# A change to a kernel

A Trainium2 kernel in Tile. Each change is traced through the code before it is run; then its result is given, and at the end why.

## The inputs

From the reference program:

~~~python
D_MODEL = 2048
BATCH = 1
SEQ = 256
DEPTH = 1
GRID_W = 64
HEAD_DIM = 128
N_Q_HEADS = 16
N_KV_HEADS = 4
Q_BLOCK = 128
ROPE_THETA = 10000.0
ROPE_AXIS_DIM = HEAD_DIM // 2
HGRN_HEADS = D_MODEL // 128
HGRN_EXPAND = 128
HGRN_HEAD_V = D_MODEL // HGRN_HEADS
HGRN_CHUNK = 64
D_FF = 4 * D_MODEL
PLE_DIM = 256
EPS = 1e-6
ATTN_Q = N_Q_HEADS * HEAD_DIM
ATTN_KV = N_KV_HEADS * HEAD_DIM
HGRN_K = HGRN_HEADS * HGRN_EXPAND
HGRN_V = HGRN_HEADS * HGRN_HEAD_V
IN_SPLITS = (ATTN_Q, ATTN_KV, ATTN_KV, HGRN_K, HGRN_K, HGRN_K, HGRN_V, HGRN_V, D_MODEL, D_MODEL)
D_IN = ATTN_Q + 2 * ATTN_KV + 3 * HGRN_K + 2 * HGRN_V + 2 * D_MODEL
kernel_name = "hybrid_gqa_axialrope_hgrn2_bidir_gated_merge"
_drawn_inputs = setup_inputs
def setup_inputs(seed: int = 0) -> dict:
    key = jax.random.key(seed)
    ks = jax.random.split(key, 20)
    f32 = jnp.float32
    nrm = lambda k, shape, scale: jax.random.normal(k, shape, f32) * scale
    gain = lambda k, shape: 1.0 + 0.05 * jax.random.normal(k, shape, f32)
    return {
        "x": jax.random.normal(ks[0], (BATCH, SEQ, D_MODEL), f32),
        "p": jax.random.normal(ks[1], (DEPTH, BATCH, SEQ, PLE_DIM), f32),
        "g_mix": gain(ks[2], (DEPTH, D_MODEL)),
        "w_in": nrm(ks[3], (DEPTH, D_MODEL, D_IN), D_MODEL ** -0.5),
        "g_q": gain(ks[4], (DEPTH, HEAD_DIM)),
        "g_k": gain(ks[5], (DEPTH, HEAD_DIM)),
        "w_o_attn": nrm(ks[6], (DEPTH, ATTN_Q, D_MODEL), ATTN_Q ** -0.5),
        "hgrn_lb": nrm(ks[7], (DEPTH + 1, 2, HGRN_K), 0.5),
        "g_hgrn": gain(ks[8], (DEPTH, HGRN_HEAD_V)),
        "w_o_hgrn": nrm(ks[9], (DEPTH, HGRN_V, D_MODEL), HGRN_V ** -0.5),
        "w_out": nrm(ks[10], (DEPTH, D_MODEL, D_MODEL), D_MODEL ** -0.5),
        "g_mlp": gain(ks[11], (DEPTH, D_MODEL)),
        "w_up": nrm(ks[12], (DEPTH, D_MODEL, D_FF), D_MODEL ** -0.5),
        "w_down": nrm(ks[13], (DEPTH, D_FF, D_MODEL), D_FF ** -0.5),
        "g_ple": gain(ks[14], (DEPTH, D_MODEL)),
        "w_ple_gate": nrm(ks[15], (DEPTH, D_MODEL, D_MODEL), D_MODEL ** -0.5),
        "w_ple": nrm(ks[16], (DEPTH, PLE_DIM, D_MODEL), PLE_DIM ** -0.5),
        "g_final": gain(ks[17], (D_MODEL,)),
    }
def setup_inputs(seed=0):
    import zlib
    import numpy as np
    out = dict(_drawn_inputs(seed))
    spreads = {}
    factors = {'g_q': 8.0, 'g_k': 8.0, 'hgrn_lb': 3.826, 'g_hgrn': 3.318, 'g_ple': 26.018}
    for name, (base, spread) in spreads.items():
        noise = np.random.default_rng([zlib.crc32(name.encode()), seed]).standard_normal(out[name].shape)
        drawn = base * np.exp(spread * noise) if base else spread * noise
        out[name] = __import__('jax').numpy.asarray(drawn.astype(out[name].dtype))
    for name, factor in factors.items():
        out[name] = (out[name] * factor).astype(out[name].dtype)
    return out
~~~

## The kernel

This version passes the check below.

~~~python
import numpy as np
import concourse.bass as bass
from concourse import mybir
F32 = mybir.dt.float32
F32R = mybir.dt.float32r
U8 = mybir.dt.uint8
AF = mybir.ActivationFunctionType
ALU = mybir.AluOpType
AX = mybir.AxisListType
PSUM = bass.MemoryType.PSUM
P = 128
D = 2048
S = 256
KT = D // P
NT = S // P
HD = 128
EPS = 1e-6
GROUPS = ["k", "v", "q0", "q1", "q2", "q3"] + [f"{c}{j}" for c in "igab" for j in range(4)]
LEVELS = (1, 2, 4, 8, 16, 32, 64)
LOAD_AHEAD = 2
PREP_AHEAD = 1
def build(tc, xT, xtok, pT, gains, gfin_in, ropet, ident_in, masks_in, ghg_in, lb_in,
          w_mov, w_st, w_oa, w_oh, w_out, w_up, w_dn, w_pg, w_ple, out):
    nc = tc.nc
    act, dve, pool, pe, sp = nc.scalar, nc.vector, nc.gpsimd, nc.tensor, nc.sync
    def view(t, off, dims):
        return bass.AP(t.tensor, t.offset + off, [list(t.ap[0])] + [list(d) for d in dims])
    MLP = ("u0", "u1", "d0", "u2", "d1", "u3", "d2", "d3")
    order = []
    def plan(arr, n, j):
        order.extend((arr, j, c) for c in range(n))
    for g in GROUPS[:6]:
        plan("in", 4, GROUPS.index(g))
    for j in range(4):
        for g in "ig":
            plan("in", 4, GROUPS.index(f"{g}{j}"))
        for h in range(4 * j, 4 * j + 4):
            order.extend(("st", 3 * h + a) for a in range(3))
    for j in range(4):
        plan("in", 4, GROUPS.index(f"a{j}"))
        plan("oa", 4, j)
        plan("in", 4, GROUPS.index(f"b{j}"))
        plan("oh", 4, j)
    for j in range(4):
        plan("out", 4, j)
    for step in MLP:
        c = int(step[1])
        if step[0] == "u":
            order.extend(("up", 16 * c + f) for f in range(16))
        else:
            for j in range(4):
                plan("dn", 4, 4 * c + j)
    order += [("ple", 0), ("ple", 1)]
    for j in range(4):
        plan("pg", 4, j)
    aps = {"in": w_mov, "st": w_st, "oa": w_oa, "oh": w_oh, "out": w_out, "up": w_up, "dn": w_dn, "pg": w_pg,
           "ple": w_ple}
    import contextlib
    with contextlib.ExitStack() as es:
        def open_pool(name, bufs=1, **kw):
            st = contextlib.ExitStack()
            p = st.enter_context(tc.tile_pool(name=name, bufs=bufs, **kw))
            return p, st
        cst, st_ = open_pool("cst"); es.enter_context(st_)
        wraw, st_ = open_pool("wraw"); es.enter_context(st_)
        com, st_ = open_pool("com"); es.enter_context(st_)
        big, st_ = open_pool("big", 6); es.enter_context(st_)
        psg, st_ = open_pool("psg", 4, space=PSUM); es.enter_context(st_)
        psm, st_ = open_pool("psm", 4, space=PSUM); es.enter_context(st_)
        cnt = [0]
        def nm(s):
            cnt[0] += 1
            return f"{s}_{cnt[0]}"
        def bigt(dt, shape):
            return big.tile(shape, dt, tag="big", name=nm("big"))
        def gps():
            return psg.tile([P, 512], F32, tag="g", name=nm("g"))
        def mps():
            return psm.tile([P, 512], F32, tag="m", name=nm("m"))
        raws, preps = {}, {}
        pos = [0, 0, 0]
        def load(i):
            key = order[i]
            r = wraw.tile([P, 2048], F32, tag="raw", bufs=3, name=nm("raw"))
            src = aps[key[0]][key[1:]]
            sp.dma_start(r, src)
            raws[i] = r
        def prep_half(i, hf):
            sl = raws[i][:, hf * 1024:(hf + 1) * 1024]
            hi = wraw.tile([P, 1024], F32R, tag="hi", bufs=4, name=nm("hi"))
            lo = wraw.tile([P, 1024], F32R, tag="lo", bufs=4, name=nm("lo"))
            act.activation(hi, sl, AF.Copy)
            dve.tensor_tensor(lo, sl, hi, ALU.subtract)
            his, los = preps.setdefault(i, ([], []))
            his.append(hi)
            los.append(lo)
        def prep(i):
            for hf in range(2):
                with tc.high_priority(None if i < 24 else 0):
                    prep_half(i, hf)
            del raws[i]
        def next_w(key):
            i = pos[0]
            assert order[i] == key, (order[i], key)
            while pos[1] < min(len(order), i + 1 + LOAD_AHEAD):
                load(pos[1]); pos[1] += 1
            while pos[2] < min(len(order), i + 1 + PREP_AHEAD):
                prep(pos[2]); pos[2] += 1
            pos[0] += 1
            return preps.pop(i)
        clock = [0.0]
        last_mm = [None]
        woven = []
        def weave(gen):
            woven.append([gen, 0.0])
        def advance(entry):
            try:
                entry[1] = clock[0] + next(entry[0])
            except StopIteration:
                woven.remove(entry)
        def tick(us):
            clock[0] += us
            for entry in woven[:2]:
                if clock[0] >= entry[1]:
                    advance(entry)
                    break
        def flush():
            while woven:
                advance(min(woven, key=lambda en: en[1]))
        def wsl(w, k, n):
            per = 1024 // n
            t = w[k // per]
            o = (k % per) * n
            return t[:, o:o + n]
        def xs(X, k):
            return X[k // 8][:, k % 8]
        def gemm_st(key, X, last=None):
            his, los = next_w(key)
            ps = gps()
            for k in range(KT):
                if k == 12 and last:
                    last()
                x = xs(X, k)
                pe.matmul(ps, wsl(his, k, P), x, start=k == 0, stop=False)
                pe.matmul(ps[:, :S], wsl(los, k, P), x[:, 0, :], start=False, stop=k == KT - 1)
                tick(0.327)
            return ps
        def merge(ps, z):
            act.activation(z, ps[:, S:], AF.Copy)
            dve.tensor_tensor(z, ps[:, :S], z, ALU.add)
            return z
        def gemm_mov(arr, j, X, last=None, stagger=False):
            ps = [gps() for _ in range(NT)]
            def chunk(c, w, ts):
                for a, ws in ((0, w[0]), (1, w[0]), (0, w[1])):
                    for kk in range(4):
                        k = 4 * c + kk
                        for t in ts:
                            last_mm[0] = pe.matmul(ps[t], xs(X, k)[:, a, t * P:(t + 1) * P], wsl(ws, kk, 512),
                                                   start=k == 0 and a == 0 and ws is w[0],
                                                   stop=k == KT - 1 and ws is w[1])
                        tick(0.216 * len(ts))
            for c in range(2 if stagger else 4):
                if c == 3 and last:
                    last()
                chunk(c, next_w((arr, j, c)), range(NT))
            if stagger:
                if last:
                    last()
                ws = [next_w((arr, j, c)) for c in (2, 3)]
                for t in range(NT):
                    for c in (2, 3):
                        chunk(c, ws[c - 2], (t,))
            return ps
        def proj(g, X):
            return gemm_mov("in", GROUPS.index(g), X)
        def to_T(srcs, X, e0, gain=None):
            yield 2.5
            for e in (e0, e0 + 2):
                tp = mps()
                for a in range(2):
                    for t in range(NT):
                        o = (e - e0 + a) * P
                        pe.transpose(tp[:, a * S + t * P:a * S + (t + 1) * P], srcs[t][:, o:o + P], ident)
                if gain is None:
                    dst = X[e // 8][:, e % 8:e % 8 + 2]
                    tv = tp.rearrange("p (e t) -> p e t", e=2)
                    act.activation(dst[:, :, 0, :], tv, AF.Copy)
                    dve.tensor_tensor(dst[:, :, 1, :], tv, dst[:, :, 0, :], ALU.subtract)
                else:
                    for a in range(2):
                        dst, tv, g = xs(X, e + a), tp[:, a * S:(a + 1) * S], gain[:, e + a:e + a + 1]
                        act.activation(dst[:, 0, :], tv, AF.Copy, scale=g)
                        dve.scalar_tensor_tensor(dst[:, 1, :], tv, g, dst[:, 0, :], ALU.mult, ALU.subtract)
                yield 0.5
        def ctile(shape, dt=F32):
            n = nm("c")
            return cst.tile(shape, dt, tag=n, name=n)
        ph1, st1 = open_pool("ph1", side="right")
        def t1(shape, tag, bufs=1, dt=F32):
            return ph1.tile(shape, dt, tag=tag, bufs=bufs, name=nm(tag))
        gn = ctile([P, 4, KT])
        ident = ctile([P, P])
        nhalf = ctile([P, 8])
        masks = ctile([P, len(LEVELS), P], U8)
        ghg = ctile([P, HD])
        lbt = ctile([P, 2, 2, KT])
        ctile([P, 104])
        rp = t1([P, 2, 2 * NT, HD], "qT")
        mkf = t1([P, len(LEVELS), P], "pt")
        xf = bigt(F32, [P, KT, S])
        xg = bigt(F32, [P, KT, S])
        Hx = [bigt(F32R, [P, 8, 2, S]) for _ in range(2)]
        Hm = []
        quarter = lambda X, qd: X[qd // 2][:, 4 * (qd % 2):4 * (qd % 2) + 4]
        def load_x(qd):
            sp.dma_start(xf[:, 4 * qd:4 * qd + 4], xT[:, 4 * qd:4 * qd + 4])
        def split(X, src, qd, part=slice(0, 4)):
            hq = quarter(X, qd)[:, part]
            act.activation(hq[:, :, 0, :], src, AF.Copy)
            dve.tensor_tensor(hq[:, :, 1, :], src, hq[:, :, 0, :], ALU.subtract)
        def scale_x(qd, eng):
            q4 = slice(4 * qd, 4 * qd + 4)
            eng.tensor_tensor(xg[:, q4], xf[:, q4], gn[:, 0, q4].unsqueeze(2).to_broadcast([P, 4, S]), ALU.mult)
            split(Hx, xg[:, q4], qd)
        dve.memset(nhalf, -0.5)
        sp.dma_start(gn, gains)
        raws[0] = wraw.tile([P, 2048], F32, tag="raw", bufs=3, name=nm("raw"))
        for a in range(2):
            k2, w2 = slice(2 * a, 2 * a + 2), slice(1024 * a, 1024 * a + 1024)
            sp.dma_start(xf[:, k2], xT[:, k2])
            sp.dma_start(raws[0][:, w2], w_mov[order[0][1:]][:, w2])
        load_x(1)
        load(1)
        load_x(2)
        load(2)
        load_x(3)
        pos[1] = 3
        for a in range(2):
            k2 = slice(2 * a, 2 * a + 2)
            dve.tensor_tensor(xg[:, k2], xf[:, k2], gn[:, 0, k2].unsqueeze(2).to_broadcast([P, 2, S]), ALU.mult)
            split(Hx, xg[:, k2], 0, k2)
            prep_half(0, a)
        scale_x(1, dve)
        scale_x(2, pool)
        prep(1)
        scale_x(3, pool)
        pos[2] = 2
        def rsq(outt, v, n):
            pool.tensor_tensor(outt, v, nhalf[:, :n], ALU.pow)
        def bcast_r(rt, R):
            ps = mps()
            for t in range(NT):
                pe.matmul(ps[:, t * P:(t + 1) * P], rt[:, t:t + 1].to_broadcast([P, P]), ident,
                          start=True, stop=True)
            dve.tensor_copy(R, ps[:, :S])
        rtok = ctile([P, NT])
        rtok_s = ctile([P, NT])
        xss = ctile([P, NT, 2])
        R0 = t1([P, S], "R0")
        ropeg = t1([P, 2, 2, NT, HD], "ropeg")
        lmx = ctile([P, 2, KT])
        lex = ctile([P, 2, 2, KT])
        lsum = ctile([P, 2, KT])
        low = ctile([P, 2, KT])
        oml = ctile([P, 2, KT])
        have_r = []
        def setup():
            for ap, src in ((ident, ident_in), (rp, ropet), (mkf, masks_in), (ghg, ghg_in), (lbt, lb_in)):
                sp.dma_start(ap, src)
            yield 12.0
            xt = bigt(F32, [P, NT, D])
            for t in range(NT):
                for a in range(2):
                    with tc.issue_after(last_mm[0].ins):
                        xh = xt[:, t, 1024 * a:1024 * a + 1024]
                        sp.dma_start(xh, xtok[t][:, 1024 * a:1024 * a + 1024])
                        act.activation(xh, xh, AF.Square, accum_out=xss[:, t, a:a + 1])
                    yield 2.6
            dve.tensor_tensor(rtok, xss[:, :, 0], xss[:, :, 1], ALU.add)
            dve.tensor_scalar(rtok, rtok, 1.0 / D, EPS, ALU.mult, ALU.add)
            rsq(rtok, rtok, NT)
            dve.tensor_scalar(rtok_s, rtok, HD ** -0.5, None, ALU.mult)
            for w in (1, 0):
                for t in range(NT):
                    for a in range(2):
                        pool.tensor_tensor(ropeg[:, w, a, t], rp[:, 0, NT * a + t], rp[:, 1, 2 * w + a], ALU.mult)
            have_r.append(True)
            yield 20.0
            with tc.issue_after(last_mm[0].ins):
                bcast_r(rtok, R0)
            dve.tensor_copy(masks, mkf)
            Hm.extend(bigt(F32R, [P, 8, 2, S]) for _ in range(2))
            for qd in range(4):
                xq = xg[:, 4 * qd:4 * qd + 4]
                pool.tensor_tensor(xq, xq, R0.unsqueeze(1).to_broadcast([P, 4, S]), ALU.mult)
                split(Hm, xq, qd)
                yield 3.0
            dve.tensor_tensor(lmx, lbt[:, 0], lbt[:, 1], ALU.max)
            dve.tensor_tensor(lex, lbt, lmx.unsqueeze(1).to_broadcast([P, 2, 2, KT]), ALU.subtract)
            act.activation(lex, lex, AF.Exp)
            dve.tensor_tensor(lsum, lex[:, 0], lex[:, 1], ALU.add)
            dve.reciprocal(lsum, lsum)
            dve.tensor_tensor(low, lex[:, 0], lsum, ALU.mult)
            dve.tensor_tensor(oml, lex[:, 1], lsum, ALU.mult)
        def heads_T(ps, w, tag, pause):
            zas = []
            for t in range(NT):
                ss = t1([P, 4], "ss", 2)
                scr = t1([P, HD], "scr", 2)
                for h in range(4):
                    act.activation(scr, ps[t][:, h * HD:(h + 1) * HD], AF.Square,
                                   scale=rtok_s[:, t:t + 1], accum_out=ss[:, h:h + 1])
                rs = t1([P, 4], "rs", 2)
                dve.tensor_scalar(rs, ss, EPS, None, ALU.add)
                rsq(rs, rs, 4)
                dve.tensor_scalar(rs, rs, rtok[:, t:t + 1], None, ALU.mult)
                zn = com.tile([P, 4, HD], F32, tag="ya", bufs=2, name=nm("zn"))
                for h in range(4):
                    act.activation(zn[:, h], ps[t][:, h * HD:(h + 1) * HD], AF.Copy, scale=rs[:, h:h + 1])
                za = t1([P, 4, HD], "za", 2)
                zb = t1([P, 4, HD], "zb", 1)
                cg = ropeg[:, w, 0, t].unsqueeze(1).to_broadcast([P, 4, HD])
                dve.tensor_tensor(za, zn, cg, ALU.mult)
                zs = view(zn, HD // 2, [[HD, 4], [-HD // 2, 2], [1, HD // 2]])
                sg = view(ropeg[:, w, 1, t], 0, [[0, 4], [HD // 2, 2], [1, HD // 2]])
                dve.tensor_tensor(zb.rearrange("p h (a b) -> p h a b", a=2), zs, sg, ALU.mult)
                dve.tensor_tensor(za, za, zb, ALU.add)
                zas.append(za)
            yield pause
            dstT = t1([P, 4, 2, S], tag, 1, F32R)
            for t in range(NT):
                tp = mps()
                for h in range(4):
                    pe.transpose(tp[:, h * P:(h + 1) * P], zas[t][:, h], ident)
                tv = tp.rearrange("p (h t) -> p h t", h=4)
                hi, lo = (dstT[:, :, a, t * P:(t + 1) * P] for a in range(2))
                act.activation(hi, tv, AF.Copy)
                dve.tensor_tensor(lo, tv, hi, ALU.subtract)
                yield 2.0 if t == 0 else 3.0
            return dstT
        kT = None
        def make_kT(ps):
            nonlocal kT
            while not have_r:
                yield 0.5
            kT = yield from heads_T(ps, 1, "kT", 18.0)
        va = t1([P, NT, 2, 512], "va", 1, F32R)
        TERMS = ((0, 0), (1, 0), (0, 1))
        SC = HD ** -0.5
        def attend(j, ps):
            qT = yield from heads_T(ps, 0, "qT", 7.0)
            probs, pts = {}, {}
            for i in range(6):
                if i < 4:
                    sc = mps()
                    for t in range(NT):
                        for n, (a, b) in enumerate(TERMS):
                            pe.matmul(sc[:, t * S:(t + 1) * S], qT[:, i, a, t * P:(t + 1) * P], kT[:, j, b],
                                      start=n == 0, stop=n == 2)
                    mx = t1([P, NT], "mx", 2)
                    dve.tensor_reduce(mx, sc.rearrange("p (t s) -> p t s", t=NT), AX.X, ALU.max)
                    dve.tensor_scalar(mx, mx, -SC, None, ALU.mult)
                    pr = com.tile([P, NT, S], F32, tag="yb", bufs=2, name=nm("pr"))
                    sm = t1([P, NT], "sm", 2)
                    for t in range(NT):
                        act.activation(pr[:, t], sc[:, t * S:(t + 1) * S], AF.Exp, bias=mx[:, t:t + 1], scale=SC,
                                       accum_out=sm[:, t:t + 1])
                    dve.reciprocal(sm, sm)
                    for t in range(NT):
                        dve.tensor_scalar(pr[:, t], pr[:, t], sm[:, t:t + 1], None, ALU.mult)
                    probs[i] = pr
                    yield 1.5
                if 0 <= i - 2 < 4:
                    pt = pts.pop(i - 2)
                    av = mps()
                    for s in range(NT):
                        for n, (a, b) in enumerate(TERMS):
                            pe.matmul(av[:, :S], va[:, s, a, j * HD:(j + 1) * HD], pt[:, s, b],
                                      start=s == n == 0, stop=s == NT - 1 and n == 2)
                    o = xs(OA, 4 * j + i - 2)
                    act.activation(o[:, 0, :], av[:, :S], AF.Copy)
                    dve.tensor_tensor(o[:, 1, :], av[:, :S], o[:, 0, :], ALU.subtract)
                    yield 1.5
                if 0 <= i - 1 < 4:
                    pr = probs.pop(i - 1)
                    tp = mps()
                    for s in range(NT):
                        for t in range(NT):
                            pe.transpose(tp[:, s * S + t * P:s * S + (t + 1) * P], pr[:, t, s * P:(s + 1) * P], ident)
                    pt = t1([P, NT, 2, S], "pt", 1, F32R)
                    tv = tp.rearrange("p (s t) -> p s t", s=NT)
                    act.activation(pt[:, :, 0], tv, AF.Copy)
                    dve.tensor_tensor(pt[:, :, 1], tv, pt[:, :, 0], ALU.subtract)
                    pts[i - 1] = pt
                yield 3.0
        weave(setup())
        ps = proj("k", Hx)
        weave(make_kT(ps))
        ps = proj("v", Hx)
        assert have_r
        for t in range(NT):
            act.activation(va[:, t, 0], ps[t], AF.Copy, scale=rtok[:, t:t + 1])
            dve.scalar_tensor_tensor(va[:, t, 1], ps[t], rtok[:, t:t + 1], va[:, t, 0], ALU.mult, ALU.subtract)
        OA = [bigt(F32R, [P, 8, 2, S]) for _ in range(2)]
        for j in range(4):
            weave(attend(j, proj(f"q{j}", Hx)))
        ps_i0 = proj("i0", Hm)
        flush()
        st1.close()
        ph2, st2 = open_pool("ph2", side="right")
        def t2(shape, tag, bufs=2, dt=F32):
            return ph2.tile(shape, dt, tag=tag, bufs=bufs, name=nm(tag))
        OH = [bigt(F32R, [P, 8, 2, S]) for _ in range(2)]
        def scan_head(h, q, T, vi, gg):
            hh = h % 4
            KK = t2([P, 2, S], "KK")
            dve.tensor_scalar(KK, T, -1.0, 1.0, ALU.mult, ALU.add)
            KS = t2([P, S], "KS", 1)
            pool.tensor_tensor(KS, KK[:, 0], KK[:, 1], ALU.add)
            QQ = t2([P, 2, S], "QQ")
            dve.tensor_tensor(QQ, q.unsqueeze(1).to_broadcast([P, 2, S]), view(T, S, [[-S, 2], [1, S]]), ALU.mult)
            SD = t2([P, NT, P], "SD")
            tiles = lambda ap: ap[:, :S].rearrange("p (t s) -> p t s", t=NT)
            def merged(t, off, L, n):
                return view(t, off, [[2 * L, n], [S + L, 2], [1, L]])
            def keys(L):
                kc = t2([P, S], "kc")
                act.activation(kc.rearrange("p (n a b) -> p n a b", a=2, b=L), merged(KK, 0, L, S // (2 * L)), AF.Copy)
                return kc
            kc = keys(1)
            yield 5.0
            for li, L in enumerate(LEVELS):
                pl = mps()
                for t in range(NT):
                    pe.matmul(pl[:, t * P:(t + 1) * P], kc[:, t * P:(t + 1) * P], merged(QQ, t * P, L, P // (2 * L)),
                              start=True, stop=True)
                nb = S // L
                kv, qv = merged(KK, 0, L, nb // 2), merged(QQ, 0, L, nb // 2)
                dve.tensor_tensor(kv, kv, view(T, 1, [[2, nb // 2], [nb - 1, 2], [0, L]]), ALU.mult)
                if L < 64:
                    kc = keys(2 * L)
                dve.tensor_tensor(qv, qv, view(T, nb + 1, [[2, nb // 2], [-(nb + 1), 2], [0, L]]), ALU.mult)
                if li == 0:
                    act.activation(SD, tiles(pl), AF.Copy)
                else:
                    dve.copy_predicated(SD, masks[:, li].unsqueeze(1).to_broadcast([P, NT, P]), tiles(pl))
                if L < 64:
                    Tn = t2([P, 2, nb // 2], f"T{2 * L}", 1)
                    pool.tensor_tensor(Tn, view(T, 0, [[nb, 2], [2, nb // 2]]),
                                       view(T, 1, [[nb, 2], [2, nb // 2]]), ALU.mult)
                    T = Tn
                if L == 2:
                    pd = mps()
                    for t in range(NT):
                        pe.matmul(pd[:, t * P:(t + 1) * P], KS[:, t * P:(t + 1) * P], q[:, t * P:(t + 1) * P],
                                  start=True, stop=True)
                    dve.copy_predicated(SD, masks[:, 0].unsqueeze(1).to_broadcast([P, NT, P]), tiles(pd))
                yield {1: 3.5, 64: 2.6}.get(L, 2.0)
            px = mps()
            pe.matmul(px[:, P:2 * P], KK[:, 0, 0:P], QQ[:, 1, P:2 * P], start=True, stop=True)
            pe.matmul(px[:, 0:P], KK[:, 1, P:2 * P], QQ[:, 0, 0:P], start=True, stop=True)
            SX = t2([P, NT, P], "SX", 1)
            act.activation(SX, tiles(px), AF.Copy)
            yield 2.0
            po = mps()
            for t in range(NT):
                ov = po[:, t * P:(t + 1) * P]
                pe.matmul(ov, SD[:, t], vi[:, t, hh * P:(hh + 1) * P], start=True, stop=False)
                pe.matmul(ov, SX[:, t], vi[:, 1 - t, hh * P:(hh + 1) * P], start=False, stop=True)
            ss = t2([P, NT], "ss")
            og = t2([P, NT, P], "og", 1)
            for t in range(NT):
                act.activation(og[:, t], po[:, t * P:(t + 1) * P], AF.Square, scale=HD ** -0.5,
                               accum_out=ss[:, t:t + 1])
            dve.tensor_scalar(ss, ss, EPS, None, ALU.add)
            rsq(ss, ss, NT)
            for t in range(NT):
                dve.scalar_tensor_tensor(og[:, t], po[:, t * P:(t + 1) * P], ss[:, t:t + 1],
                                         gg[:, t, hh * P:(hh + 1) * P], ALU.mult, ALU.mult)
            yield 4.0
            tp = mps()
            for t in range(NT):
                pe.transpose(tp[:, t * P:(t + 1) * P], og[:, t], ident)
            o = xs(OH, h)
            act.activation(o[:, 0, :], tp[:, :S], AF.Copy)
            dve.tensor_tensor(o[:, 1, :], tp[:, :S], o[:, 0, :], ALU.subtract)
        for j in range(4):
            ps = proj(f"i{j}", Hm) if j else ps_i0
            vi = t2([P, NT, 512], "vi")
            for t in range(NT):
                act.activation(vi[:, t], ps[t], AF.Copy)
            ps = proj(f"g{j}", Hm)
            gg = t2([P, NT, 512], "gg")
            for t in range(NT):
                act.activation(gg[:, t], ps[t], AF.Sigmoid)
                dve.tensor_tensor(gg[:, t], ps[t], gg[:, t], ALU.mult)
                g4 = gg[:, t].rearrange("p (h v) -> p h v", h=4)
                pool.tensor_tensor(g4, g4, ghg.unsqueeze(1).to_broadcast([P, 4, HD]), ALU.mult)
            for h in range(4 * j, 4 * j + 4):
                ps = gemm_st(("st", 3 * h), Hm)
                q = t2([P, S], "q")
                sg = t2([P, S], "sg")
                merge(ps, q)
                act.activation(sg, q, AF.Sigmoid)
                dve.tensor_tensor(q, q, sg, ALU.mult)
                T = t2([P, 2, S], "T1")
                for d in range(2):
                    ps = gemm_st(("st", 3 * h + 1 + d), Hm)
                    merge(ps, T[:, d])
                    act.activation(T[:, d], T[:, d], AF.Sigmoid)
                    dve.tensor_scalar(T[:, d], T[:, d], oml[:, d, h:h + 1], low[:, d, h:h + 1], ALU.mult, ALU.add)
                weave(scan_head(h, q, T, vi, gg))
        ctok = lambda tag: [com.tile([P, 512], F32, tag=tag, bufs=2, name=nm(tag)) for _ in range(NT)]
        MX = None
        for j in range(4):
            ya, yb = ctok("ya"), ctok("yb")
            ps = proj(f"a{j}", Hm)
            for t in range(NT):
                act.activation(ya[t], ps[t], AF.Sigmoid)
            ps = gemm_mov("oa", j, OA)
            for t in range(NT):
                dve.tensor_tensor(ya[t], ps[t], ya[t], ALU.mult)
            ps = proj(f"b{j}", Hm)
            for t in range(NT):
                act.activation(yb[t], ps[t], AF.Sigmoid)
            if j == 0:
                flush()
                st2.close()
                ph3, st3 = open_pool("ph3", side="right")
                MX = [ph3.tile([P, 8, 2, S], F32R, tag=f"MX{i}", name=nm("MX")) for i in range(2)]
                ph3.tile([P, 120], F32, tag="pad", name=nm("pad"))
            ps = gemm_mov("oh", j, OH)
            for t in range(NT):
                dve.tensor_tensor(yb[t], ps[t], yb[t], ALU.mult)
                dve.tensor_tensor(ya[t], ya[t], yb[t], ALU.add)
            weave(to_T(ya, MX, 4 * j))
        xr = bigt(F32, [P, NT, D])
        for t in range(NT):
            sp.dma_start(xr[:, t], xtok[t])
        H1 = [bigt(F32R, [P, 8, 2, S]) for _ in range(2)]
        rows = lambda j: [xr[:, t, 512 * j:512 * j + 512] for t in range(NT)]
        sums = [ctile([P, NT, 4]) for _ in range(3)]
        rr = [ctile([P, NT]) for _ in range(3)]
        def squares(i, j, t):
            act.activation(junk(), rows(j)[t], AF.Square, accum_out=sums[i][:, t, j:j + 1])
        def row_r(i, ts=slice(0, NT)):
            r = rr[i][:, ts]
            dve.tensor_reduce(r, sums[i][:, ts], AX.X, ALU.add)
            dve.tensor_scalar(r, r, 1.0 / D, EPS, ALU.mult, ALU.add)
            rsq(r, r, ts.stop - ts.start)
        junk = lambda: com.tile([P, 512], F32, tag="yb", bufs=2, name=nm("junk"))
        for j in range(4):
            ps = gemm_mov("out", j, MX, last=flush)
            for t in range(NT):
                dve.tensor_tensor(rows(j)[t], ps[t], rows(j)[t], ALU.add)
                squares(0, j, t)
            weave(to_T(rows(j), H1, 4 * j, gn[:, 1]))
        UA = UB = Hp = t4 = None
        r1s = ctile([P, NT])
        for step in MLP:
            c = int(step[1])
            if step[0] == "u":
                for f in range(16):
                    ps = gemm_st(("up", c * 16 + f), H1, last=flush if c == f == 0 else None)
                    if c == f == 0:
                        st3.close()
                        ph4, st4 = open_pool("ph4", side="right")
                        def t4(shape, tag, bufs=2, dt=F32):
                            return ph4.tile(shape, dt, tag=tag, bufs=bufs, name=nm(tag))
                        row_r(0)
                        dve.tensor_tensor(r1s, rr[0], rr[0], ALU.mult)
                        UA = [bigt(F32R, [P, 8, 2, S]) for _ in range(2)]
                        UB = [t4([P, 8, 2, S], f"UB{i}", 1, F32R) for i in range(2)]
                        t4([P, 120], "pad", 1)
                    r = merge(ps, t4([P, S], "r"))
                    uu = t4([P, S], "uu")
                    dve.scalar_tensor_tensor(uu, r, 0.0, r, ALU.max, ALU.mult)
                    u = xs(UA if c % 2 == 0 else UB, f)
                    act.activation(u[:, 0, :], uu, AF.Copy)
                    dve.tensor_tensor(u[:, 1, :], uu, u[:, 0, :], ALU.subtract)
                continue
            if c == 3:
                Hp = [bigt(F32R, [P, 8, 2, S]) for _ in range(2)]
            for j in range(4):
                ps = gemm_mov("dn", 4 * c + j, UA if c % 2 == 0 else UB)
                for t in range(NT):
                    xj = rows(j)[t]
                    dve.scalar_tensor_tensor(xj, ps[t], r1s[:, t:t + 1], xj, ALU.mult, ALU.add)
                    if c == 3:
                        squares(1, j, t)
                if c == 3:
                    weave(to_T(rows(j), Hp, 4 * j, gn[:, 2]))
        pH = bigt(F32R, [P, 2, 2, S])
        pf = com.tile([P, 2, S], F32, tag="ya", bufs=2, name=nm("pf"))
        gfin = bigt(F32, [P, D])
        sp.dma_start(pf, pT)
        sp.dma_start(gfin, gfin_in)
        act.activation(pH[:, :, 0, :], pf, AF.Copy)
        dve.tensor_tensor(pH[:, :, 1, :], pf, pH[:, :, 0, :], ALU.subtract)
        PP = bigt(F32, [P, NT, D])
        for c in range(2):
            his, los = next_w(("ple", c))
            for j in (2 * c, 2 * c + 1):
                ps = [gps() for _ in range(NT)]
                for a, ws in ((0, his), (1, his), (0, los)):
                    for k in range(2):
                        for t in range(NT):
                            pe.matmul(ps[t], pH[:, k, a, t * P:(t + 1) * P], wsl(ws, 2 * (j % 2) + k, 512),
                                      start=k == 0 and a == 0 and ws is his, stop=k == 1 and ws is los)
                        tick(0.433)
                for t in range(NT):
                    act.activation(PP[:, t, 512 * j:512 * j + 512], ps[t], AF.Copy)
        row_r(1)
        for j in range(4):
            ps = gemm_mov("pg", j, Hp, last=flush, stagger=j == 3)
            for t in range(NT):
                z = com.tile([P, 512], F32, tag="ya", bufs=2, name=nm("z"))
                xj = rows(j)[t]
                act.activation(z, ps[t], AF.Sigmoid, scale=rr[1][:, t:t + 1])
                dve.tensor_tensor(z, z, PP[:, t, 512 * j:512 * j + 512], ALU.mult)
                dve.tensor_tensor(xj, xj, z, ALU.add)
                squares(2, j, t)
                if j < 3:
                    pool.tensor_tensor(xj, xj, gfin[:, 512 * j:512 * j + 512], ALU.mult)
                    continue
                row_r(2, slice(t, t + 1))
                r = rr[2][:, t:t + 1]
                for i in range(4):
                    xi = rows(i)[t]
                    if i == 3:
                        dve.scalar_tensor_tensor(xi, xi, r, gfin[:, 512 * i:512 * i + 512], ALU.mult, ALU.mult)
                    elif i % 2 == 0:
                        dve.tensor_scalar(xi, xi, r, None, ALU.mult)
                    else:
                        act.activation(xi, xi, AF.Copy, scale=r)
                    sp.dma_start(out[t][:, 512 * i:512 * i + 512], xi)
        st4.close()
def _stationary(w, n):
    return np.ascontiguousarray(w.reshape(KT, P, n, P).transpose(2, 1, 0, 3).reshape(n, P, D))
def _moving(w):
    return np.ascontiguousarray(w.reshape(4, 4, P, -1, 512).transpose(3, 0, 2, 1, 4).reshape(-1, 4, P, D))
def _feat(v):
    return np.moveaxis(v.reshape(v.shape[:-1] + (KT, P)), -1, 0)
def kernel(x, p, g_mix, w_in, g_q, g_k, w_o_attn, hgrn_lb, g_hgrn, w_o_hgrn, w_out,
           g_mlp, w_up, w_down, g_ple, w_ple_gate, w_ple, g_final):
    import concourse.bacc as bacc
    import concourse.tile as tile
    from concourse.bass_utils import run_bass_kernel_spmd
    A = lambda a: np.asarray(a)
    x, p, w_in = A(x)[0], A(p)[0, 0], A(w_in)[0]
    perm = np.concatenate([np.r_[0:32], np.r_[64:96], np.r_[32:64], np.r_[96:128]])
    o = 0
    cols = {}
    for name, n in (("q", 2048), ("k", 512), ("v", 512), ("qr", 2048), ("ff", 2048), ("fb", 2048),
                    ("i", 2048), ("g", 2048), ("ga", 2048), ("gr", 2048)):
        cols[name] = w_in[:, o:o + n]
        o += n
    def hperm(w):
        return w.reshape(D, -1, HD)[:, :, perm].reshape(D, -1)
    cols["q"], cols["k"] = hperm(cols["q"]), hperm(cols["k"])
    w_mov = np.concatenate([_moving(cols[c]) for c in ("k", "v", "q", "i", "g", "ga", "gr")])
    sq, sf, sb = (_stationary(cols[c], 16) for c in ("qr", "ff", "fb"))
    w_st = np.stack([sq, sf, sb], 1).reshape(48, P, D)
    w_dn = _moving(A(w_down)[0].reshape(4, D, D).transpose(1, 0, 2).reshape(D, 4 * D))
    w_pl = np.ascontiguousarray(A(w_ple)[0].reshape(2, P, 2, 2, 512).transpose(2, 1, 3, 0, 4).reshape(2, P, D))
    gains = np.stack([_feat(A(g)) for g in (A(g_mix)[0], A(g_mlp)[0], A(g_ple)[0], A(g_final))], 1)
    t = np.arange(S)
    inv = (10000.0 ** (-np.arange(0, 64, 2, dtype=np.float32) / 64)).astype(np.float32)
    ar = (t // 64).astype(np.float32)[:, None] * inv
    ac = (t % 64).astype(np.float32)[:, None] * inv
    ang = np.concatenate([ar, ac], 1).astype(np.float32)
    cos = np.concatenate([np.cos(ang), np.cos(ang)], 1)
    sin = np.concatenate([-np.sin(ang), np.sin(ang)], 1)
    tok = lambda a: a.reshape(NT, P, HD).transpose(1, 0, 2)
    rope = np.zeros((P, 2, 2 * NT, HD), np.float32)
    rope[:, 0, :NT], rope[:, 0, NT:] = tok(cos), tok(sin)
    for w, g in enumerate((A(g_q)[0], A(g_k)[0])):
        rope[:, 1, 2 * w] = g[perm][None]
        rope[:, 1, 2 * w + 1] = np.roll(g[perm], HD // 2)[None]
    ii = np.arange(P)
    masks = np.stack([ii[:, None] == ii[None]] +
                     [(ii[:, None] // (2 * L) == ii[None] // (2 * L)) & (ii[:, None] // L != ii[None] // L)
                      for L in LEVELS[1:]], 1).astype(np.float32)
    feed = {
        "xT": np.ascontiguousarray(x.reshape(S, KT, P).transpose(2, 1, 0)),
        "xtok": np.ascontiguousarray(x.reshape(NT, P, D)),
        "pT": np.ascontiguousarray(p.reshape(S, 2, P).transpose(2, 1, 0)),
        "gains": np.ascontiguousarray(gains),
        "gfin_in": np.ascontiguousarray(np.broadcast_to(A(g_final)[None], (P, D))),
        "ropet": rope,
        "ident_in": np.eye(P, dtype=np.float32),
        "masks_in": masks,
        "ghg_in": np.ascontiguousarray(np.broadcast_to(A(g_hgrn)[0][None], (P, HD))),
        "lb_in": np.ascontiguousarray(_feat(A(hgrn_lb))),
        "w_mov": w_mov,
        "w_st": w_st,
        "w_oa": _moving(A(w_o_attn)[0]),
        "w_oh": _moving(A(w_o_hgrn)[0]),
        "w_out": _moving(A(w_out)[0]),
        "w_up": _stationary(A(w_up)[0], 64),
        "w_dn": w_dn,
        "w_pg": _moving(A(w_ple_gate)[0]),
        "w_ple": w_pl,
    }
    nc = bacc.Bacc("TRN2", target_bir_lowering=False, num_devices=1)
    args = [nc.dram_tensor(n, a.shape, mybir.dt.from_np(a.dtype), kind="ExternalInput").ap() for n, a in feed.items()]
    out = nc.dram_tensor("out_x", (NT, P, D), F32, kind="ExternalOutput").ap()
    with tile.TileContext(nc) as tc:
        build(tc, *args, out)
    r = run_bass_kernel_spmd(nc, [feed], core_ids=[0])
    return np.asarray(r.results[0]["out_x"]).reshape(1, S, D)
~~~

## The check

Each version is built for the chip and then run in the instruction-level simulator with its race detector on. The run must end, and the outputs must be finite and agree with the reference within bounds. A version can fail by a data race, a semaphore race, a deadlock, NaN or inf, wrong values, a read of memory that it has not written, or a refusal by the build. The simulator fills memory that was never written with NaN and refuses most reads of bytes that still belong to an earlier tile. Tile gives a tile its slot at its first write; tiles of one tag take their slots in the order in which the code first writes them, while other ready work may be reordered; a deadlock over slots is found when the kernel is built. The race detector takes semaphore waits and drains, with what follows from them, as order. Queue order serves between TensorE's matmuls and transposes, except in the row-tile case below; on another engine it does not order a compute instruction's write after an earlier compute instruction's read, whatever the distance. It also counts as data races, when nothing orders them, two engines on one PSUM bank and 32-partition quadrant, reads included; two matmuls from different row tiles of one tiling mode into one bank and quadrant; and two Pool instructions in which different Q7 cores both read or both write the same 16 partitions, the cores being counted from each operand's start partition. A wait on an engine's compute instruction covers its earlier compute instructions. Most reads of SBUF or PSUM bytes last written under another tensor's name are refused, padding included.

## Change 1, to the kernel above

~~~diff
--- before.py
+++ after.py
@@ -17,6 +17,7 @@
 EPS = 1e-6
 GROUPS = ["k", "v", "q0", "q1", "q2", "q3"] + [f"{c}{j}" for c in "igab" for j in range(4)]
 LEVELS = (1, 2, 4, 8, 16, 32, 64)
+HALVES = (slice(0, 256), slice(256, 512))
 LOAD_AHEAD = 2
 PREP_AHEAD = 1
 def build(tc, xT, xtok, pT, gains, gfin_in, ropet, ident_in, masks_in, ghg_in, lb_in,
@@ -151,12 +152,13 @@
             return z
         def gemm_mov(arr, j, X, last=None, stagger=False):
             ps = [gps() for _ in range(NT)]
-            def chunk(c, w, ts):
+            def chunk(c, w, ts, cols=slice(0, 512)):
                 for a, ws in ((0, w[0]), (1, w[0]), (0, w[1])):
                     for kk in range(4):
                         k = 4 * c + kk
                         for t in ts:
-                            last_mm[0] = pe.matmul(ps[t], xs(X, k)[:, a, t * P:(t + 1) * P], wsl(ws, kk, 512),
+                            last_mm[0] = pe.matmul(ps[t][:, cols], xs(X, k)[:, a, t * P:(t + 1) * P],
+                                                   wsl(ws, kk, 512)[:, cols],
                                                    start=k == 0 and a == 0 and ws is w[0],
                                                    stop=k == KT - 1 and ws is w[1])
                         tick(0.216 * len(ts))
@@ -169,8 +171,9 @@
                     last()
                 ws = [next_w((arr, j, c)) for c in (2, 3)]
                 for t in range(NT):
-                    for c in (2, 3):
-                        chunk(c, ws[c - 2], (t,))
+                    chunk(2, ws[0], (t,))
+                    for cols in HALVES if t else (slice(0, 512),):
+                        chunk(3, ws[1], (t,), cols)
             return ps
         def proj(g, X):
             return gemm_mov("in", GROUPS.index(g), X)
@@ -205,7 +208,7 @@
         masks = ctile([P, len(LEVELS), P], U8)
         ghg = ctile([P, HD])
         lbt = ctile([P, 2, 2, KT])
-        ctile([P, 104])
+        ctile([P, 102])
         rp = t1([P, 2, 2 * NT, HD], "qT")
         mkf = t1([P, len(LEVELS), P], "pt")
         xf = bigt(F32, [P, KT, S])
@@ -349,7 +352,7 @@
         TERMS = ((0, 0), (1, 0), (0, 1))
         SC = HD ** -0.5
         def attend(j, ps):
-            qT = yield from heads_T(ps, 0, "qT", 7.0)
+            qT = yield from heads_T(ps, 0, "qT", 7.0 if j else 12.0)
             probs, pts = {}, {}
             for i in range(6):
                 if i < 4:
@@ -429,7 +432,7 @@
                 act.activation(kc.rearrange("p (n a b) -> p n a b", a=2, b=L), merged(KK, 0, L, S // (2 * L)), AF.Copy)
                 return kc
             kc = keys(1)
-            yield 5.0
+            yield 7.0
             for li, L in enumerate(LEVELS):
                 pl = mps()
                 for t in range(NT):
@@ -540,7 +543,7 @@
             sp.dma_start(xr[:, t], xtok[t])
         H1 = [bigt(F32R, [P, 8, 2, S]) for _ in range(2)]
         rows = lambda j: [xr[:, t, 512 * j:512 * j + 512] for t in range(NT)]
-        sums = [ctile([P, NT, 4]) for _ in range(3)]
+        sums = [ctile([P, NT, 4 + i // 2]) for i in range(3)]
         rr = [ctile([P, NT]) for _ in range(3)]
         def squares(i, j, t):
             act.activation(junk(), rows(j)[t], AF.Square, accum_out=sums[i][:, t, j:j + 1])
@@ -617,20 +620,22 @@
             for t in range(NT):
                 z = com.tile([P, 512], F32, tag="ya", bufs=2, name=nm("z"))
                 xj = rows(j)[t]
-                act.activation(z, ps[t], AF.Sigmoid, scale=rr[1][:, t:t + 1])
-                dve.tensor_tensor(z, z, PP[:, t, 512 * j:512 * j + 512], ALU.mult)
-                dve.tensor_tensor(xj, xj, z, ALU.add)
-                squares(2, j, t)
+                for n, cols in enumerate(HALVES if j == 3 else (slice(0, 512),)):
+                    zc, xc = z[:, cols], xj[:, cols]
+                    act.activation(zc, ps[t][:, cols], AF.Sigmoid, scale=rr[1][:, t:t + 1])
+                    dve.tensor_tensor(zc, zc, PP[:, t, 512 * j:512 * j + 512][:, cols], ALU.mult)
+                    dve.tensor_tensor(xc, xc, zc, ALU.add)
+                    act.activation(junk()[:, cols], xc, AF.Square, accum_out=sums[2][:, t, j + n:j + n + 1])
                 if j < 3:
                     pool.tensor_tensor(xj, xj, gfin[:, 512 * j:512 * j + 512], ALU.mult)
                     continue
                 row_r(2, slice(t, t + 1))
                 r = rr[2][:, t:t + 1]
-                for i in range(4):
+                for i in (0, 3, 1, 2):
                     xi = rows(i)[t]
                     if i == 3:
                         dve.scalar_tensor_tensor(xi, xi, r, gfin[:, 512 * i:512 * i + 512], ALU.mult, ALU.mult)
-                    elif i % 2 == 0:
+                    elif i == 2:
                         dve.tensor_scalar(xi, xi, r, None, ALU.mult)
                     else:
                         act.activation(xi, xi, AF.Copy, scale=r)
~~~

### Trace

**Step 1. The diff, hunk by hunk.**
- `HALVES`: two 256-column slices.
- `chunk`: gains `cols`, which narrows the matmul output (one `psg` bank) and the weights.
- Stagger branch: for t=1, chunk 3 runs per half.
- Pad: `ctile([P, 104])` becomes 102.
- `attend`: the pause for j=0 goes from 7.0 to 12.0. Tags `qT`, `pt`, `yb`, `m`.
- `scan_head`: the first yield goes from 5.0 to 7.0.
- `sums[2]` becomes [P, 2, 5].
- Tail: for j=3 the sigmoid, multiply, add and square run per half; output order is 0, 3, 1, 2 and i=0 moves to ScalarE.

**Step 2. Half-column matmuls.** Does the second half lose its partial sum? `start` is true only for k=0, a=0, in chunk 0, over all 512 columns. Chunk 3 has k=12..15, so nothing clears the bits. The Trainium skill's PSUM page says that `last_mm` behaves as a plain accumulate, so the stop on the first half leaves the second half adding normally. Shapes are [128, 256] against [128, 256], and `ps[t][:, cols]` stays in one bank.

**Step 3. Bank sharing in the tail.** Can `act.activation(zc, ps[t][:, cols], ...)` for half 0 meet matmuls on half 1? All matmuls are emitted inside `gemm_mov`, before the sigmoid, and Tile orders two engines on one bank of a tensor whatever the columns. The read waits for the later half.

**Step 4. `sums[2]`.** Columns j=0,1,2 take n=0; j=3 writes columns 3 and 4. `row_r(2, ...)` reduces five columns, all written under that name. `junk()[:, cols]` is never read back.

**Step 5. Output loop.** Rows 0 and 1 use ScalarE scaling by `r`, row 2 VectorE, row 3 multiplies by `r` and `gfin`. Rows 0 to 2 already carry `gfin`. The values are the same as before.

**Step 6. Space.** The pad drops 8 bytes and `sums[2]` grows by 8 (32 to 40). In raw bytes: `cst` 3808, `wraw` 57344, `com` 8192, `big` 98304, largest right pool `ph2` 41968: 209616 of about 212,800. Rounding each small tile to 32 bytes adds some 200 bytes, so 3 KiB remain.

**Step 7. The clock for the attention weave.** Does the longer pause change how two `attend` generators interleave? A `proj` makes 4·3·4 = 48 ticks of 0.432. `k` is ticks 1–48, `v` 49–96, `q0` 97–144, `q1` 145–192, `q2` 193–240, `q3` 241–288. Setup runs at 1, 29, 36, 43, 50, 57, 104, 111, 118, 125 and ends at 132; `make_kT` ends at 112. Nothing else is woven when `attend(0)` enters after tick 144. A yield of 3.0 costs 7 ticks and 1.5 costs 4, absent a collision.

**Step 8. `attend(0)` with 12.0.** Heads at 145 (62.64). Resume at 74.64, hence tick 173; second half 178; then
- i=0 scores 185, i=1 scores 196, `pt0` 200;
- i=2 scores 207, av0 211, `pt1` 215;
- i=3 scores 222, av1 226, `pt2` 230;
- i=4 av2 237, `pt3` 241;
- i=5 av3 248; end 259.

**Step 9. `attend(1)`, pause still 7.0.** Heads at 193 (83.376). 90.376 gives tick 210 for the first qT half. 92.72 gives 215, but `attend(0)` takes that tick first, so 216 (93.312). Then i=0 scores 223, resume 227, i=1 scores 234, `pt0` 238 (102.816), i=2 scores 245 (105.84), av0 at 107.34, hence tick 249.

**Step 10. The qT overlap.** qT of `attend(1)` is first written from code at 210, while `attend(0)` reads its qT until 222, with one slot. The blocked copies hold two `m` banks (210, 216); av0, the `pt1` transposes and scores 3 of `attend(0)` can cycle through the other two. None of them needs the new qT, so other ready work passes the blocked copy. With 7.0 the same overlap existed by one tick (210 against 211). This place closes.

**Step 11. The `pt` overlap.** `pt = t1([P, NT, 2, S], "pt", 1, F32R)` has one slot for both generators. Code order is now:
- 238: `attend(1)` writes pt(1,0);
- 241: `attend(0)` writes pt(0,3);
- 248: `attend(0)` takes `av = mps()` and reads pt(0,3);
- 249: `attend(1)` takes `av = mps()` and reads pt(1,0).

pt(0,3) can only get the slot once pt(1,0) is released, which needs the matmuls of 249. Those first-write an `m` tile that comes after the `m` tile of 248 in the tag. First writes of a tag keep code order, so 249 waits for the first matmul of 248. That matmul reads `pt[:, s, b]` of pt(0,3), which waits for the slot. The cycle is slot `pt` → av(1,0) → order of tag `m` → av(0,3) → slot `pt`. A free bank among the four does not help, since the order is what blocks.

**Step 12. Was this closed before?** With 7.0, `attend(0)` has `pt2` at 219, av2 226, `pt3` 230, av3 237; `attend(1)` writes pt(1,0) at 238. The last read preceded the first foreign write by one tick. Five extra microseconds move `attend(0)` by 11 ticks; `attend(1)` stays, since only `j == 0` is lengthened. The nearest margins in the deciding ticks are 0.024 (248 at 107.136 against 107.112; 245 at 105.84 against 105.816), far above float rounding.

**Step 13. `scan_head` pause.** The 7.0 shifts every head equally; its bufs=1 tags (`KS`, `T2`.., `SX`, `og`) would need a similar replay with 0.327 ticks. It comes later in the program and cannot undo step 11.

**Step 14. Weighing.** The tail changes close on numbers and on bank-level ordering. The added pause should make the two attention generators swap over the single `pt` slot against the order of the `m` tag, on every schedule that keeps tag order. The forecast is a slot deadlock found when the kernel is built. The remaining doubt is the hand replay of the ticks.

Verdict before the run: it deadlocks (chance of passing: 13 in 100).

### Result

The version deadlocked.

~~~text
DeadlockException: Deadlock detected!
Tile pt_235_1228 (needed by I-1229, InstActivation from kernel.py::396) is waiting for a slot of tag 'pt' of pool 'ph1' (bufs=1); all of that tag's slots are held by pt_226_1202.
Tile za_300_1577 (needed by I-1579, InstTensorTensor from kernel.py::327) is waiting for a slot of tag 'za' of pool 'ph1' (bufs=2); all of that tag's slots are held by za_257_1356, za_263_1376.
Tile zb_307_1598 (needed by I-1600, InstTensorTensor from kernel.py::330) is waiting for a slot of tag 'zb' of pool 'ph1' (bufs=1); all of that tag's slots are held by zb_301_1578.
Tile hi_414_2184 (needed by I-2186, InstActivation from kernel.py::93) is waiting for a slot of tag 'hi' of pool 'wraw' (bufs=4); all of that tag's slots are held by hi_399_2093, hi_401_2097, hi_405_2134, hi_407_2138.
Tile g_409_2142 (needed by I-2143, InstMatmult from kernel.py::145) is waiting for a slot of tag 'g' of pool 'psg' (bufs=4); all of that tag's slots are held by g_285_1513, g_286_1514, g_381_1987, g_382_1988.
Tile raw_425_2276 (needed by I-2277, InstDMACopy from kernel.py::87) is waiting for a slot of tag 'raw' of pool 'wraw' (bufs=3); all of that tag's slots are held by raw_404_2132, raw_413_2182, raw_419_2229.
If the tiles on a line above must be live at the same time, raise bufs= for their tag or give some of them another tag.
  line 714, in kernel: with tile.TileContext(nc) as tc:
~~~

## Trying a fix

Step 11 found this: by recount `pt_226` is pt(1,0) of tick 238, holding the one slot, and `pt_235` is pt(0,3) of tick 241, waiting. The line `7.0 if j else 12.0` set it off; the repair returns attention to its passing order without extra space.

~~~diff
--- before.py
+++ after.py
@@ -353,5 +353,5 @@
         SC = HD ** -0.5
         def attend(j, ps):
-            qT = yield from heads_T(ps, 0, "qT", 7.0 if j else 12.0)
+            qT = yield from heads_T(ps, 0, "qT", 7.0)
             probs, pts = {}, {}
             for i in range(6):
~~~

With 7.0 the last read of pt(0,3) is coded at tick 237, before pt(1,0) at 238, and attention is as in the passing kernel. The hidden risk is the 7.0 in `scan_head`: a head spans about 97 ticks and heads start 48 apart. `KS`, the `T` tags, `SX` and `og` are still last used before the next head writes them, and `kc` keeps two live. The tail's five sums are all written. Space is unchanged. Chance of passing: 89 in 100.

The patched version stopped with an error in the simulator.

~~~text
RuntimeError: I-16133: start=False matmul into g_2855_16008 outside an open accumulation group in that PSUM bank (none started, already stopped, or the data belongs to another group): missing start=True?
~~~

### A second try, on top of the first

The build now ends, so the slot fault is gone; a fault that it hid shows, which step 2 had judged harmless. By id count, `g_2855` is the t=1 bank of the last `pg` product: from 16008, 28 ids go to the remaining weight loads and splits and 96 to matmuls, 24 each for chunks 0 and 1, 12 each for chunks 2 and 3 of t=0, 12 for chunk 2 of t=1 and 12 for its first half of chunk 3. I-16133 is then the first matmul of `slice(256, 512)`. The first half's last matmul already had `stop` true, by `k == KT - 1 and ws is w[1]`, and closed the bank's group. This repair stops only in the half that ends at 512; another `start=True` would lose the sum.

~~~diff
--- before.py
+++ after.py
@@ -161,5 +161,5 @@
                                                    wsl(ws, kk, 512)[:, cols],
                                                    start=k == 0 and a == 0 and ws is w[0],
-                                                   stop=k == KT - 1 and ws is w[1])
+                                                   stop=k == KT - 1 and ws is w[1] and cols.stop == 512)
                         tick(0.216 * len(ts))
             for c in range(2 if stagger else 4):
~~~

Every full-width call has `cols.stop == 512`, so its flags stay; only the first half of chunk 3 loses its stop. The group opened by chunk 0 then lasts until the last matmul of the second half. The risk is a check that wants the left columns stopped before `act.activation` reads them, but the message speaks of one group per bank, and the first half's stop closed the right columns too. The sums and slots do not change. Chance of passing: 88 in 100.

The patched version passed the check.

The run confirms both repairs together in simulation; the patched version was not run on a chip. Both faults are cured for the check: attention has its former order, and the bank's group stays open for both halves. By the rule quoted in step 2, the sums on a chip would be the same either way, so the second repair only answers the simulator's rule. The patch gives up the longer pause in `attend` and keeps the tail's halves and the 7.0 in `scan_head`. Each try changed one line: after the first the build ended, and after the second the check passed.

## Why change 1 failed

While a tile holds a single slot, its readers must not need a tile of another tag that comes, in code order, after one whose first write itself waits for that slot. That rests on the checker's rule that tiles of one tag are first written in code order. Before the change pt(0,3) was written at 230 and last read at 237, one tick before pt(1,0).

The second fault has another rule. The simulator keeps one accumulation group per PSUM bank and 32-partition quadrant, whatever the columns. A `stop` closes it for all columns of the bank on the quadrants that its matmul writes, so with the flags used here a matmul with `start=False` on other columns there is refused afterwards. When a product whose group was started over the whole bank is then cut into column halves, with the flags used here only its last matmul in the bank may carry `stop` for the check. Before the change each matmul of `gemm_mov` covered all 512 columns, and the single `stop` of a bank was on its last one.

On a chip. The build stops while the instructions are being ordered, so no program exists and nothing reaches a chip.

The trace in hindsight. The forecast was right, and by the real cause of the build's stop. Step 11 decided it, on the tick lists of steps 8 and 9, and step 12 named what had protected the earlier version. The result settles the doubt about the hand replay. Of this cycle the message names only the `pt` slot, its holder and the tile that waits for it; the part of tag `m` in the cycle follows from the rule on first writes and is not printed.

The closings of steps 2 and 14 on the tail did not hold for the check. Step 2 took the rule of the chip, where the stop is a plain accumulate, and missed that the simulator refuses the second half after it. The deadlock hid this until the first repair. Steps 3 to 5 agree with the pass of the patched version.

Step 13 is loose where it says that the 7.0 shifts every head equally: two heads share the ticks and a collision costs one, so in a replay with 0.327 ticks the first level of head 0 moves by 6 ticks and that of head 1 by 5. It left the single-slot tags unreplayed; the patched version keeps the 7.0 and passed.

To carry over. When a pause in one of two interleaved generators changes, replay the ticks of both for every single-slot tag they share. Check that no reader of the tile that holds the slot needs a tile of another tag that follows, in code order, one whose first write waits for that slot. An overlap alone is no fault, as `qT` shows: the `m` tiles taken at 210 and 216 are written before the blocked copies. When a matmul in an open group is cut into column parts of one bank, let only the last part stop the group, and test the flags against the simulator's rule as well as the chip's.
